# Final output block split into half-row steps, with value loads and mixed-table copies rescheduled at the start of the scan phase

A Trainium2 kernel in raw Bass, reviewed for correctness before it was run.

## The reference

~~~python
import jax, jax.numpy as jnp
from jax import lax
import numpy as np
D_MODEL = 1024
BATCH = 1
SEQ = 256
DEPTH = 1
DEC_BATCH = 1
DEC_SEQ = 2048
PAST_LEN = 512
GRID_W = 64
N_HEADS_GLA = 4
HEAD_DK = 128
HEAD_DV = 256
GLA_KDIM = N_HEADS_GLA * HEAD_DK
GLA_VDIM = N_HEADS_GLA * HEAD_DV
GATE_RANK = 16
GATE_NORM = 16.0
CHUNK = 64
N_FGROUPS = 4
FGROUP_CH = 128
FOURIER_DIM = N_FGROUPS * FGROUP_CH
ROPE_BASE = 10000.0
EPS = 1e-6
IN_DIM = 2 * GLA_KDIM + 2 * GLA_VDIM + 2 * GATE_RANK + 2 * FOURIER_DIM + 2 * D_MODEL
kernel_name = "hybrid_gla_fnet_diffusion_step"
def _rmsnorm(x, g):
    xf = x.astype(jnp.float32)
    xf = xf * lax.rsqrt(jnp.mean(xf * xf, axis=-1, keepdims=True) + EPS)
    return xf.astype(x.dtype) * g
def _grid_rope(n_tokens):
    rows = n_tokens // GRID_W
    r = jnp.repeat(jnp.arange(rows), GRID_W).astype(jnp.float32)
    col = jnp.tile(jnp.arange(GRID_W), rows).astype(jnp.float32)
    n_freq = HEAD_DK // 4
    freqs = ROPE_BASE ** (-jnp.arange(n_freq, dtype=jnp.float32) / n_freq)
    ang = jnp.concatenate([r[:, None] * freqs, col[:, None] * freqs], axis=-1)
    return jnp.cos(ang), jnp.sin(ang)
def _apply_rope(x, cos, sin):
    B, T, H, Dk = x.shape
    nf = Dk // 4
    xr = x.reshape(B, T, H, 2, 2, nf)
    x1, x2 = xr[..., 0, :], xr[..., 1, :]
    c = cos.reshape(T, 2, nf)[None, :, None].astype(x.dtype)
    s = sin.reshape(T, 2, nf)[None, :, None].astype(x.dtype)
    out = jnp.stack([x1 * c - x2 * s, x2 * c + x1 * s], axis=-2)
    return out.reshape(B, T, H, Dk)
def _gla_scan(q, k, v, g, s0):
    B, T, H, Dk = q.shape
    Dv = v.shape[-1]
    n = T // CHUNK
    f32 = jnp.float32
    qc = q.astype(f32).reshape(B, n, CHUNK, H, Dk)
    kc = k.astype(f32).reshape(B, n, CHUNK, H, Dk)
    vc = v.astype(f32).reshape(B, n, CHUNK, H, Dv)
    bc = jnp.cumsum(g.astype(f32).reshape(B, n, CHUNK, H, Dk), axis=2)
    b_last = bc[:, :, -1]
    q_dec = qc * jnp.exp(bc)
    k_inv = kc * jnp.exp(-bc)
    mask = jnp.tril(jnp.ones((CHUNK, CHUNK), dtype=bool))
    scores = jnp.where(mask, jnp.einsum('bnihd,bnjhd->bnhij', q_dec, k_inv), 0.0)
    o_intra = jnp.einsum('bnhij,bnjhe->bnihe', scores, vc)
    k_to_end = kc * jnp.exp(b_last[:, :, None] - bc)
    d_state = jnp.einsum('bnjhd,bnjhe->bnhde', k_to_end, vc)
    decay = jnp.exp(b_last)
    def step(s, inp):
        dec, ds = inp
        return dec[..., None] * s + ds, s
    s_final, s_prev = lax.scan(step, s0.astype(f32),
                               (jnp.moveaxis(decay, 1, 0), jnp.moveaxis(d_state, 1, 0)))
    s_prev = jnp.moveaxis(s_prev, 0, 1)
    o_inter = jnp.einsum('bnihd,bnhde->bnihe', q_dec, s_prev)
    o = (o_intra + o_inter).reshape(B, T, H, Dv)
    return o, s_final
def _layer(x, cond, s_f0, s_b0, rope, w_ada, b_ada, norm_g, w_in, w_af, b_af, w_ab, b_ab,
           gla_norm_g, w_four, w_proj_a, w_proj_b, w_out):
    B, T, _ = x.shape
    ada = jax.nn.silu(cond) @ w_ada + b_ada
    shift, scale, gate = jnp.split(ada, 3, axis=-1)
    h = _rmsnorm(x, norm_g) * (1 + scale[:, None]) + shift[:, None]
    z = h @ w_in
    sizes = (GLA_KDIM, GLA_KDIM, GLA_VDIM, GLA_VDIM, GATE_RANK, GATE_RANK,
             FOURIER_DIM, FOURIER_DIM, D_MODEL, D_MODEL)
    idx = [int(i) for i in np.cumsum(sizes)[:-1]]
    q, k, v, gate_a, r_f, r_b, u, gate_b, mg_a, mg_b = jnp.split(z, idx, axis=-1)
    q = q.reshape(B, T, N_HEADS_GLA, HEAD_DK)
    k = k.reshape(B, T, N_HEADS_GLA, HEAD_DK)
    v = v.reshape(B, T, N_HEADS_GLA, HEAD_DV)
    if rope is not None:
        q = _apply_rope(q, rope[0], rope[1])
        k = _apply_rope(k, rope[0], rope[1])
    q = q * (HEAD_DK ** -0.5)
    g_f = (jax.nn.log_sigmoid((r_f @ w_af + b_af).astype(jnp.float32)) / GATE_NORM).reshape(B, T, N_HEADS_GLA, HEAD_DK)
    g_b = (jax.nn.log_sigmoid((r_b @ w_ab + b_ab).astype(jnp.float32)) / GATE_NORM).reshape(B, T, N_HEADS_GLA, HEAD_DK)
    o_f, s_f = _gla_scan(q, k, v, g_f, s_f0)
    o_b, s_b = _gla_scan(q[:, ::-1], k[:, ::-1], v[:, ::-1], g_b[:, ::-1], s_b0)
    o = (o_f + o_b[:, ::-1]).astype(x.dtype)
    o = _rmsnorm(o, gla_norm_g).reshape(B, T, GLA_VDIM) * jax.nn.silu(gate_a)
    y_a = o @ w_proj_a
    uf = u.reshape(B, T, N_FGROUPS, FGROUP_CH).astype(jnp.float32)
    four = jnp.real(jnp.fft.fft2(uf, axes=(1, 3), norm="ortho")).astype(x.dtype)
    four = jnp.einsum('btgc,gcd->btgd', four, w_four).reshape(B, T, FOURIER_DIM) * jax.nn.silu(gate_b)
    y_b = four @ w_proj_b
    merged = jax.nn.sigmoid(mg_a) * y_a + jax.nn.sigmoid(mg_b) * y_b
    x = x + gate[:, None] * (merged @ w_out)
    return x, s_f, s_b
def setup_inputs(seed: int = 0) -> dict:
    key = jax.random.key(seed)
    ks = jax.random.split(key, 24)
    f32 = jnp.float32
    nrm = lambda k, shape, s: jax.random.normal(k, shape, f32) * s
    st_shape = (DEC_BATCH, DEPTH, N_HEADS_GLA, HEAD_DK, HEAD_DV)
    return {
        "x_prompt": nrm(ks[0], (BATCH, SEQ, D_MODEL), 1.0),
        "x_sample": nrm(ks[1], (DEC_BATCH, DEC_SEQ, D_MODEL), 1.0),
        "state_gla_fwd": nrm(ks[2], st_shape, 1.0),
        "state_gla_bwd": nrm(ks[3], st_shape, 1.0),
        "c": nrm(ks[4], (DEC_BATCH, D_MODEL), 1.0),
        "c_ctx": nrm(ks[5], (D_MODEL,), 1.0),
        "w_ada": nrm(ks[6], (DEPTH, D_MODEL, 3 * D_MODEL), 0.5 * D_MODEL ** -0.5),
        "b_ada": nrm(ks[7], (DEPTH, 3 * D_MODEL), 0.02),
        "norm_g": 1.0 + nrm(ks[8], (DEPTH, D_MODEL), 0.02),
        "w_in": nrm(ks[9], (DEPTH, D_MODEL, IN_DIM), D_MODEL ** -0.5),
        "w_alpha_fwd": nrm(ks[10], (DEPTH, GATE_RANK, GLA_KDIM), GATE_RANK ** -0.5),
        "b_alpha_fwd": nrm(ks[11], (DEPTH, GLA_KDIM), 0.02),
        "w_alpha_bwd": nrm(ks[12], (DEPTH, GATE_RANK, GLA_KDIM), GATE_RANK ** -0.5),
        "b_alpha_bwd": nrm(ks[13], (DEPTH, GLA_KDIM), 0.02),
        "gla_norm_g": 1.0 + nrm(ks[14], (DEPTH, HEAD_DV), 0.02),
        "w_four": nrm(ks[15], (DEPTH, N_FGROUPS, FGROUP_CH, FGROUP_CH), FGROUP_CH ** -0.5),
        "w_proj_a": nrm(ks[16], (DEPTH, GLA_VDIM, D_MODEL), GLA_VDIM ** -0.5),
        "w_proj_b": nrm(ks[17], (DEPTH, FOURIER_DIM, D_MODEL), FOURIER_DIM ** -0.5),
        "w_out": nrm(ks[18], (DEPTH, D_MODEL, D_MODEL), D_MODEL ** -0.5),
        "final_norm_g": 1.0 + nrm(ks[19], (D_MODEL,), 0.02),
    }
def reference(x_prompt, x_sample, state_gla_fwd, state_gla_bwd, c, c_ctx, w_ada, b_ada, norm_g,
              w_in, w_alpha_fwd, b_alpha_fwd, w_alpha_bwd, b_alpha_bwd, gla_norm_g, w_four,
              w_proj_a, w_proj_b, w_out, final_norm_g):
    b_p = x_prompt.shape[0]
    rope = _grid_rope(x_sample.shape[1])
    hp, hs = x_prompt, x_sample
    new_f, new_b = [], []
    for l in range(DEPTH):
        params = (w_ada[l], b_ada[l], norm_g[l], w_in[l], w_alpha_fwd[l], b_alpha_fwd[l],
                  w_alpha_bwd[l], b_alpha_bwd[l], gla_norm_g[l], w_four[l], w_proj_a[l],
                  w_proj_b[l], w_out[l])
        zeros = jnp.zeros((b_p, N_HEADS_GLA, HEAD_DK, HEAD_DV), jnp.float32)
        hp, sf, sb = _layer(hp, c_ctx[None, :], zeros, zeros, None, *params)
        new_f.append(sf.astype(x_prompt.dtype))
        new_b.append(sb.astype(x_prompt.dtype))
        hs, _, _ = _layer(hs, c, state_gla_fwd[:, l], state_gla_bwd[:, l], rope, *params)
    y_prompt = _rmsnorm(hp, final_norm_g)
    y_sample = _rmsnorm(hs, final_norm_g)
    new_state_fwd = jnp.stack(new_f, axis=1)
    new_state_bwd = jnp.stack(new_b, axis=1)
    return (y_prompt, y_sample, new_state_fwd, new_state_bwd)
_drawn_inputs = setup_inputs
def setup_inputs(seed=0):
    import zlib
    import numpy as np
    out = dict(_drawn_inputs(seed))
    spreads = {}
    factors = {'state_gla_fwd': 8.0,
     'state_gla_bwd': 8.0,
     'b_alpha_fwd': 5.591,
     'b_alpha_bwd': 5.597,
     'gla_norm_g': 8.0,
     'final_norm_g': 2.835}
    for name, (base, spread) in spreads.items():
        noise = np.random.default_rng([zlib.crc32(name.encode()), seed]).standard_normal(out[name].shape)
        drawn = base * np.exp(spread * noise) if base else spread * noise
        out[name] = __import__('jax').numpy.asarray(drawn.astype(out[name].dtype))
    for name, factor in factors.items():
        out[name] = (out[name] * factor).astype(out[name].dtype)
    return out
~~~

## The kernel before

This version passed the check below.

Parts that the change does not touch are left out, as marked.

~~~python
from contextlib import ExitStack
import numpy as np
import concourse.bass as bass
from concourse import mybir
F32 = mybir.dt.float32
F32R = mybir.dt.float32r
BF16 = mybir.dt.bfloat16
U32 = mybir.dt.uint32
ALU = mybir.AluOpType
ACT = mybir.ActivationFunctionType
P = 128
D = 1024
KT = D // P
LAT, CTX = 2048, 256
TOK = LAT + CTX
NT = TOK // P
LT = LAT // P
HEADS, DK, DV = 4, 128, 256
BLOCKS = [(0, 512), (512, 512), (1024, 512), (1536, 512), (2048, 256)]
NB = len(BLOCKS)
RANK = 16
GATE_NORM = 16.0
EPS = 1e-6
GROUPS = 4
KA = KT + GROUPS
MB = 256
NM = TOK // MB
NP = 3
BW = 384
PW = 2 * BW
TP = PW // P
HK = KT // 2
PAIRS = ([("qk", 0), ("u", 0), ("v", 0), ("ga", 0), ("qk", 1), ("u", 1), ("v", 1), ("ga", 1),
          ("qk", 2), ("v", 2), ("ga", 2), ("ga", 3), ("qk", 3), ("v", 3), ("gb", 0), ("gb", 1)]
         + [("mg", i) for i in range(8)])
NW = len(PAIRS)
NPROD = 7
RING = 8
GATE_SLOTS = 6
NBANK = 5
GATE_BANK = 5
GATE_WINDOW = 1
X_WINDOW = 18
ADA_WINDOW = 21
LOW_POOL_H = (3, 5)
HALF, QUART, EIGHTH = LAT // 2, LAT // 4, LAT // 8
ZT = 8
ITEMS = [("odd", 3), ("odd", 2), ("odd", 1), ("odd", 0), ("ctx", None), ("even", 3), ("even", 2), ("even", 1), ("even", 0)]
SUMMED = (1, 2, 3, 6)
PLAIN = (0, 4, 5)
C_COND, C_NG, C_BADA, C_GG, C_BAF, C_BAB, C_ALL = 0, 16, 24, 48, 50, 54, 58
K_ID, K_UP, K_DW, K_ALL = 0, 128, 256, 384
def build(nc, io, scratch):
# ... lines 54 to 65 left out
    with ctx:
# ... lines 67 to 77 left out
        def sem(name):
            return ctx.enter_context(nc.semaphore(name))
        bank = [ctx.enter_context(nc.psum_tensor(f"bank{n}", [P, 512], F32)) for n in range(8)]
# ... lines 81 to 166 left out
        KEPT_PLACES = [*range(LT - 1, 0, -1), NT - 1, LT]
        KEPT_STEP = (4, 4, 5, 5, 6, 6, *range(7, NT))
        V_FIRST = 9
# ... lines 170 to 175 left out
        TERMS = [(0, "kept", x) for x in KEPT_PLACES]
        STEP_TERMS = []
# ... lines 178 to 185 left out
        NTERM = len(TERMS)
        NKEPT = len(KEPT_PLACES)
        STEPS = [(head, x) for head in range(HEADS) for x in range(NT)]
# ... lines 189 to 217 left out
        PA_HI = (104448, 112640, 133120, 141312, 149504, 157696, 49152, 71680)
        PA_LO = (108544, 116736, 137216, 145408, 153600, 161792, 165888, 75776)
        pwa = [[place(at[j], f"pwa{j}{q}", [P, KT, P], F32R) for q, at in enumerate((PA_HI, PA_LO))] for j in range(8)]
        pwa_raw = [place(at, f"pwa_raw{j}", [P, KT, P]) for j, at in enumerate(PA_LO)]
        in_a = [[place(at, f"in_a{n}{q}", [P, KT, 512], F32R) for q, at in enumerate(pair_at)]
                for n, pair_at in enumerate(((32768, 88064), (0, 16384)))]
        in_a_raw = [place(at, f"in_a_raw{n}", [P, KT, 512]) for n, at in enumerate((88064, 16384))]
        mg_a = [place(171008 + 4096 * n, f"mg_a{n}", [P, 2, 512]) for n in range(4)]
        me_st = [place(187392 + 2048 * n, f"me_st{n}", [P, 512]) for n in range(4)]
        OW_HI = (55296, 59392, 63488, 67584, 79872, 83968, 120832, 124928)
        OW_LO = (129024, 195584, 199680, 203776, 104448, 108544, 112640, 116736)
        ow = [[place(at[k], f"ow{k}{q}", [P, D], F32R) for q, at in enumerate((OW_HI, OW_LO))] for k in range(KT)]
        ow_raw = [place(at, f"ow_raw{k}", [P, D]) for k, at in enumerate(OW_LO)]
        me_hi = [place(at, f"me_hi{n}", [P, KT, MB], F32R) for n, at in enumerate((0, 32768))]
        me_lo = [place(at, f"me_lo{n}", [P, KT, MB], F32R) for n, at in enumerate((8192, 40960))]
        me_ld = place(16384, "me_ld", [P, KT, MB])
        r5 = Region(kept + 133120)
        fng = r5("fng", [P, D])
        gate_b = r5("gate_b", [P, D])
        res_gate = r5("res_gate", [P, 2, D])
        x_in = r5("x_in", [P, 2, D])
        yt = r5("yt", [P, 2, D])
        junk3 = r5("junk3", [P, D], BF16)
        rms3 = r5("rms3", [P, 2, 2])
        assert r5.at <= kept + 171008
        s_rows = sem("s_rows")
        s_rowt, s_cols, s_silc = sem("s_rowt"), sem("s_cols"), sem("s_silc")
        s_big = [sem(f"s_big{n}") for n in range(4)]
        s_ada, s_adar, s_adat, s_mod = sem("s_ada"), sem("s_adar"), sem("s_adat"), sem("s_mod")
        s_x0 = [sem(f"s_x0{n}") for n in range(2)]
        s_xt0 = sem("s_xt0")
        s_hv0, s_ha0 = sem("s_hv0"), sem("s_ha0")
        s_xl = [sem(f"s_xl{n}") for n in range(2)]
        s_sq, s_var, s_rs, s_xn = sem("s_sq"), sem("s_var"), sem("s_rs"), sem("s_xn")
        s_s, s_hh, s_hl, s_hlp = sem("s_s"), sem("s_hh"), sem("s_hl"), sem("s_hlp")
        s_raw = [sem(f"s_raw{n}") for n in range(2)]
# ... lines 254 to 295 left out
        NTILE = 8 * NB
        BANK_ORDER = (6, 7, 2, 3, 0, 1, 4, 5)
        GATES_B = [len(range(n, NTILE, GATE_SLOTS)) for n in range(GATE_SLOTS)]
        PA_IN_BLOCK = {0: (0,), 1: (1, 2, 3), 2: (4, 5, 6), 4: (7,)}
        FOLDED, MISC_BANK = 18, 6
        Z_BANKS = (0, 1, 4, 5)
        ITEM_BANKS = ((2, 3), (0, 1), (4, 5))
        LAST = NP * NW - 1
        def pair(n):
            return (n // NW, n % NW, *PAIRS[n % NW])
        GROUP = (0, 1, 2, 3, 0, 2, 3)
# ... lines 307 to 309 left out
        H_SUMS = (0, 2, 1, 3, 0, 4, 0)
# ... lines 311 to 324 left out
        W_SUMS = (0, 3, 1, 2, 0, 0, 4)
# ... lines 326 to 369 left out
        X_SQUARES = {(X_WINDOW + s // 2 - 1 + s % 2, (4, 0)[s % 2]): s for s in range(TP)}
        X_MEANS = {(w, j + 1): s for (w, j), s in X_SQUARES.items()}
        X_SCALED = {(w, j + 2): s for (w, j), s in X_SQUARES.items()}
# ... lines 373 to 405 left out
        FOLDS = [13] * 4 + [17] * 4 + [11] * 2 + [21] * 4 + [24] * 4
# ... lines 407 to 419 left out
        def tile_bank(n):
            return bank[BANK_ORDER[n % 8]]
        def out_bank(slot, u, h):
            return bank[BANK_ORDER[4 * slot + 2 * u + h]]
        def dif_home(i):
# ... lines 425 to 436 left out
        def _(sp):
# ... lines 438 to 479 left out
            sp.dma_start(walp_raw[:, :, :], io["w_alpha"]).then_inc(s_wal, 16)
            def store_pair(n):
                p, w, kind, i = pair(n)
                t0 = p * PW
# ... lines 484 to 512 left out
            for p in range(NP):
                for w in range(NW):
# ... lines 515 to 565 left out
                    if p + 1 == NP and w == ADA_WINDOW + 2:
                        sp.wait_ge(s_grst, 32)
                        for d, name in ((1, "state_bwd"), (0, "state_fwd")):
                            sp.dma_start(s0[:, d, :, :], io[name].rearrange("h p c -> p h c")).then_inc(s_s0, 16)
            sp.wait_ge(s_p, NPROD * (LAST + 1))
            n_v = NW * (NP - 1) + max(w for w in range(NW) if PAIRS[w][0] == "v")
            for n in (n_v, n_v + 1):
# ... lines 573 to 585 left out
            def load_queries(head):
                n, d = head % 2, kept_way(head)
                sp.dma_start(kk[n][:, 1 - d, :], qk_dec[4 + head, :, 1 - d]).then_inc(s_ql[n], 16)
                sp.dma_start(qd[n][:, :, :], qk_dec[head]).then_inc(s_ql[n], 16)
            def load_mixed(g):
                sp.dma_start(uf[:, g, :], u_dram[g]).then_inc(s_big[g], 16)
            def load_gates(head):
                sp.dma_start(ga_ld[head % 2][:, :, :], ga_dram[2 * head:2 * head + 2].rearrange("e p n -> p e n")
                             ).then_inc(s_gl[head % 2], 16)
            def store_state(head, d):
                sp.dma_start(io[("new_fwd", "new_bwd")[d]][head], fin[:, head % 2, d, :]).then_inc(s_fst, 16)
            sp.dma_start(v_ld[0][:, 12:16, :], v_dram[0, :, 12:16]).then_inc(s_v12, 16)
            store_pair(LAST)
            load_values(0, 0, 12)
            load_values(0, 16, NT)
            load_queries(0)
            load_gates(0)
            for n in range(2):
                sp.wait_ge(s_ost[n], 16 * stored_before(LAST + 1 + (LAST + 1 + n) % 2))
            sp.wait_ge(s_ql[0], 32)
            load_keys(1)
            load_first_values(1)
            sp.wait_ge(s_pu, NKEPT)
            store_state(0, kept_way(0))
            for head in range(HEADS):
                for b in range(NB):
                    t0, n = head_tokens(head, b)
                    if b == NB - 1 and head + 2 <= HEADS:
# ... lines 614 to 703 left out
            for m in range(NTILE):
# ... lines 705 to 725 left out
                elif b == NB - 1 and j == 3:
                    sp.dma_start(fng[:, :], io["final_norm_g"].to_broadcast([P, D])).then_inc(s_rows, 16)
                    sp.dma_start(gate_b[:, :], io["b_gate"].to_broadcast([P, D])).then_inc(s_rows, 16)
                    for r in range(2):
                        sp.dma_start(res_gate[:, r, :], gate_dram[r:r + 1].to_broadcast([P, D])).then_inc(s_rows, 16)
                elif b == NB - 1 and j == 5:
                    for u in range(2):
                        sp.dma_start(x_in[:, u, :], io["x"][u * P:u * P + P, :]).then_inc(s_xin[u], 16)
            def load_me(b):
                sp.dma_start(me_ld[:, :, :], (me_dram[:, :, 0:MB] if isinstance(b, int) else me_dram[:, :, bass.ds(b * MB, MB)]
                                              ).rearrange("k p n -> p k n")).then_inc(s_mel, 16)
            for s in range(4):
                sp.wait_ge(s_mest[s], 16 * (GATES_B[s] + NTILE // 4))
            def out_block(b, final):
                if not final:
                    sp.wait_ge(s_ml, b + 1)
                    load_me(b + 1)
                for u in range(2):
                    if not final:
                        sp.wait_ge(s_add, 2 * b + u + 1)
                        sp.dma_start(x_in[:, u, :], io["x"][bass.ds((2 * b + u + 2) * P, P), :]).then_inc(s_xin[u], 16)
                for u in range(2):
                    sp.wait_ge(s_yn, 2 * b + u + 1)
                    y = io["y"][bass.ds((2 * b + u) * P, P), :] if not final else io["y"][(2 * b + u) * P:(2 * b + u + 1) * P, :]
                    sp.dma_start(y, yt[:, u, :]).then_inc(s_yst[u], 16)
            with sp.Fori(0, NM // 2) as i:
                for u in range(2):
                    out_block(2 * i + u, False)
            out_block(NM - 1, True)
            for u in range(2):
                sp.wait_ge(s_yst[u], 16 * NM)
        QUARTERS = [slice(q, q + PW // 4) for q in range(0, PW, PW // 4)]
        @block.gpsimd
        def _(pool):
            pool.memset(minus_half[:, :], -0.5).then_inc(s_rs, 1)
            def inverse_root(done, s, width):
                pool.tensor_tensor(rs[:, s:s + width], rs[:, s:s + width], minus_half[:, 0:width], ALU.pow).then_inc(done, 1)
            def sum_parts(out, a, b, op):
                for k in range(0, HK, 2):
                    ins = pool.tensor_tensor(out[:, k:k + 2, :], a[:, k:k + 2, :], b[:, k:k + 2, :], op)
                ins.then_inc(s_s, 1)
            def first_sum():
                sum_parts(s1, h32[:, 1, 0:HK, :], h32[:, 1, HK:KT, :], ALU.add)
            def sum_inputs(p):
                a11, a21 = h32[:, 0, 0:HK, :], h32[:, 1, 0:HK, :]
# ... lines 771 to 872 left out
            def above_middle(i):
# ... lines 874 to 883 left out
                elif kind == "even":
                    for h in range(2):
                        y, x = even_out(g, h)[1], d[:, EIGHTH * h + 1 - h:EIGHTH * h + EIGHTH]
                        for c in (slice(0, P), slice(P, EIGHTH - 1 + h)):
                            ins = pool.tensor_tensor(y[:, c], x[:, c], y[:, c], ALU.mult)
                else:
                    y = ym[:, :, LAT + P + 1:TOK][:, :, ::-1]
                    for n in range(GROUPS):
                        ins = pool.tensor_tensor(y[:, n, :], d[:, P * n + 1:P * n + P], y[:, n, :], ALU.mult)
                ins.then_inc(s_fp, 1)
            for i in range(len(ITEMS)):
                above_middle(i)
            for m in range(NTILE):
                b, j, t0, n = tile(m)
                s = m % 4
                if m >= 4:
                    pool.wait_ge(s_mest[s], 16 * (GATES_B[s] + m // 4))
                pool.wait_ge(s_yg, NTILE + m + 1)
                pool.tensor_tensor(me_st[s][:, 0:n], mg_a[s][:, 0, 0:n], mg_a[s][:, 1, 0:n], ALU.add).then_inc(s_me, 1)
            def add_block(b):
                for u in range(2):
                    pool.wait_ge(s_xin[u], 16 * (b + 1))
                    pool.wait_ge(s_og3, 2 * b + u + 1)
                    pool.tensor_tensor(yt[:, u, :], yt[:, u, :], x_in[:, u, :], ALU.add).then_inc(s_add, 1)
            with pool.Fori(0, NM // 2) as i:
                for u in range(2):
                    add_block(2 * i + u)
            add_block(NM - 1)
        @block.scalar
        def _(act):
            act.wait_ge(s_cols, 1)
            act.activation(silc[:, :, :], cols[:, C_COND:C_COND + 2 * KT].rearrange("p (s k) -> p s k", s=2),
                           ACT.Silu).then_inc(s_silc, 1)
            def squares(tile, s, done, before):
                for half in range(2):
                    if before + half:
                        act.wait_ge(done, before + half)
                    act.activation(junk[:, :], tile[:, 512 * half:512 * half + 512], ACT.Square,
                                   accum_out=ssq[:, half, s:s + 1]).then_inc(done, 1)
            for s in range(TP):
                act.wait_ge(s_x0[s // 3], 16 if s < 3 else 48)
                squares(x_tiles[s], s, s_sq, 2 * s)
            def high_weights(n, j):
                if n > LAST or j not in splits(n):
                    return
                m = NPROD * n + j
# ... lines 930 to 979 left out
            def gate_logs(p, w, i):
# ... lines 981 to 985 left out
                act.wait_ge(s_g, k + 1)
                act.activation(soft[:, :], src, ACT.Abs, bias=cols[:, C_BAF + at:C_BAF + at + 1]).then_inc(s_gc, 1)
                act.activation(src, src, ACT.Relu, scale=-1.0, bias=nbal[:, at:at + 1])
                act.wait_ge(s_gc, k + 1)
                act.activation(soft[:, :], soft[:, :], ACT.Exp, scale=-1.0).then_inc(s_exp, 1)
                act.wait_ge(s_exp, g + 1)
                act.activation(soft[:, :], soft[:, :], ACT.Ln, bias=1.0).then_inc(s_ln, 1)
            def decays(p, i):
                h, d, b = gate_unit(i)
# ... lines 995 to 1045 left out
            for p in range(NP):
                for w in range(NW):
# ... lines 1048 to 1050 left out
                    for j in range(NPROD):
# ... lines 1052 to 1084 left out
                        if p + 1 < NP and (w, j) in X_SQUARES:
                            s = X_SQUARES[w, j]
                            act.wait_ge(s_xl[s % 2], 16 * ((TP * p + s) // 2 + 1))
                            squares(x_st[s % 2], s, s_sq, 2 * (TP * (p + 1) + s))
                        if final:
                            if j:
                                high_input(p + 1, j - 1)
                            if j + 1 == NPROD:
                                high_input(p + 1, j)
            function(LAST)
            act.preload_act_table_set("natural_log_exp_and_others")
            act.wait_ge(s_tf, 3)
            act.activation(fac[:, :, :, :], tf[:, :, :, :], ACT.Exp, scale=-1.0 / GATE_NORM).then_inc(s_fac, 1)
            act.activation(mid_e[:, :, :, :].rearrange("p d h c -> p (d h) c"), mid[:, :, :], ACT.Exp, scale=-1.0 / GATE_NORM).then_inc(s_fac, 1)
            for n in range(2):
                act.wait_ge(s_g, len(use_number) + n + 1)
                act.activation(cw[:, 2 * n:2 * n + 2, :, :], bank[(7, 3)[n]][:, :].rearrange("p (g r c) -> p g r c", g=2, r=2),
                               ACT.Copy).then_inc(s_gc, 1)
            def k_out(g):
                if g < NTERM:
                    act.wait_ge(s_ds, max(g - 1, 0))
                    act.wait_ge(s_tr, g + 1)
                    act.activation(kin[:, g % 2, :], bank[turn_bank(g)][:, 0:P], ACT.Copy).then_inc(s_kin, 1)
            def scale_queries(s):
                head, x = STEPS[s]
                c = chunk_at(head, x)
                if x == 0:
                    act.wait_ge(s_ql[head % 2], 32 * (head // 2 + 1))
                for d, done in ((0, s_qf), (1, s_qb)):
                    if before(d, c) is not None:
                        act.wait_ge(s_o, max(s - 1, 0))
                        act.activation(qs[:, d, s % 2, :], qd[head % 2][:, d, c * P:c * P + P], ACT.Copy,
                                       scale=fac[:, d, head, before(d, c):before(d, c) + 1]).then_inc(done, 1)
            for g in range(NKEPT + 1):
                k_out(g)
            act.wait_ge(s_ost[1], 16 * stored_before(LAST + 2))
            scale_queries(0)
            k_out(run_term(0) + 1)
            for s in range(len(STEPS)):
                others = kept_terms(s)
                if s + 1 < len(STEPS):
                    scale_queries(s + 1)
                if others:
                    k_out(others[0] + 1)
                o = bank[2 + s % 2][:, 0:DV]
                if s:
                    act.wait_ge(s_on, s)
                act.wait_ge(s_o, s + 1)
                act.activation(junk2[:, :], o, ACT.Square, accum_out=rms[:, 0:1]).then_inc(s_sq2, 1)
                for g in others[1:]:
                    k_out(g + 1)
                if s + 1 < len(STEPS) and run_term(s + 1) is not None:
                    k_out(run_term(s + 1) + 1)
                act.wait_ge(s_sq2, s + 1)
                act.activation(rms[:, 1:2], rms[:, 0:1], ACT.Ln, scale=1.0 / DV, bias=EPS).then_inc(s_ln2, 1)
                act.wait_ge(s_ln2, s + 1)
                act.activation(rms[:, 1:2], rms[:, 1:2], ACT.Exp, scale=-0.5).then_inc(s_rs2, 1)
                if s:
                    act.wait_ge(s_ot, s - 1)
                act.wait_ge(s_rs2, s + 1)
                act.activation(on[:, s % 2, :], o, ACT.Copy, scale=rms[:, 1:2]).then_inc(s_on, 1)
            act.wait_ge(s_tab_e, 16)
            act.activation(tab_e[0][:, :, :, :], tab_e_raw[:, :, :, :], ACT.Copy).then_inc(s_pwh, 1)
# ... lines 1148 to 1160 left out
            for c, scale in enumerate((LAT * P, CTX * P)):
                for s in range(2):
                    act.activation(am[:, c, s, :], bank[MISC_BANK][:, 8 * c:8 * c + 8].rearrange("p (g z) -> p g z", z=2)[:, :, 0],
                                   ACT.Copy, scale=(1 - 2 * s) / float(np.sqrt(scale))).then_inc(s_am, 1)
            def even_part(i):
                kind, g = ITEMS[i]
# ... lines 1167 to 1183 left out
                ins.then_inc(s_es, 1)
            def high(slot, out, src, value, done):
                act.wait_ge(slot, value)
                act.activation(out, src, ACT.Copy).then_inc(done, 1)
            def high_fourier(b, g):
# ... lines 1189 to 1200 left out
            def high_gla(b):
                t0, n = BLOCKS[b]
                for q in range(4):
                    k = slice(2 * q, 2 * q + 2)
                    high(s_og[q // 2], in_a[b % 2][0][:, k, 0:n], in_a_raw[b % 2][:, k, 0:n], 16 * (b + 1), s_aih)
            def high_ow(k):
# ... lines 1207 to 1217 left out
                for j in PA_IN_BLOCK.get(b, ()):
                    high(s_wr[j % 4], pwa[j][0][:, :, :], pwa_raw[j][:, :, :], 16 * (j // 4 + 1), s_pwh)
            for b in range(NB):
                if b + 1 < NB:
                    high_gla(b + 1)
                if b == 2:
                    for k in range(4):
                        high_ow(k)
                elif b == NB - 1:
                    high(s_mel, me_hi[0][:, :, :], me_ld[:, :, :], 16, s_mh)
                    for k in range(4, KT):
                        high_ow(k)
            def root_block(b, slot, final):
                if not final:
                    act.wait_ge(s_out, 2 * b)
                    act.wait_ge(s_y, 2 * NTILE)
                    high(s_mel, me_hi[1 - slot][:, :, :], me_ld[:, :, :], 16 * (b + 2), s_mh)
                for u in range(2):
                    e = 2 * b + u
                    act.wait_ge(s_add, e + 1)
                    act.wait_ge(s_rt3, 3 * e)
                    act.wait_ge(s_yn, 2 * b)
                    act.activation(junk3[:, :], yt[:, u, :], ACT.Square, accum_out=rms3[:, u, 0:1]).then_inc(s_rt3, 1)
                    act.wait_ge(s_rt3, 3 * e + 1)
                    act.activation(rms3[:, u, 1:2], rms3[:, u, 0:1], ACT.Ln, scale=1.0 / D, bias=EPS).then_inc(s_rt3, 1)
                    act.wait_ge(s_rt3, 3 * e + 2)
                    act.activation(rms3[:, u, 1:2], rms3[:, u, 1:2], ACT.Exp, scale=-0.5).then_inc(s_rt3, 1)
            with act.Fori(0, NM // 2) as i:
                for u in range(2):
                    root_block(2 * i + u, u, False)
            root_block(NM - 1, 0, True)
        @block.vector
        def _(dve):
            dve.wait_ge(s_rowt, 1)
            dve.tensor_copy(cols[:, 0:C_ALL], bank[7][:, 0:C_ALL]).then_inc(s_cols, 1)
            dve.wait_ge(s_cols, 1)
            dve.tensor_scalar(nbal[:, :], cols[:, C_BAF:C_ALL], -1.0, None, ALU.mult).then_inc(s_cols, 1)
            def adarow_copy(n):
                dve.wait_ge(s_ada, n + 1)
                dve.tensor_copy(adarow[:, n * 512:(n + 1) * 512], bank[6 + n % 2][0:2, :]).then_inc(s_adar, 1)
            for n in range(2):
                adarow_copy(n)
            dve.wait_ge(s_sq, 2 * TP)
            dve.tensor_tensor(rs[:, :], ssq[:, 0, :], ssq[:, 1, :], ALU.add).then_inc(s_xn, 1)
            dve.wait_ge(s_xn, 1)
            dve.tensor_scalar(rs[:, :], rs[:, :], 1.0 / D, EPS, ALU.mult, ALU.add).then_inc(s_var, 1)
            dve.wait_ge(s_rs, 2)
            for s in range(TP):
                dve.tensor_scalar(x_tiles[s], x_tiles[s], rs[:, s:s + 1], None, ALU.mult).then_inc(s_xn, 1)
            def low_weights(n, j):
                if n > LAST or j not in splits(n):
                    return
                dve.wait_ge(s_whi, split_count(n, j))
# ... lines 1271 to 1297 left out
            def add_product(n, step):
# ... lines 1299 to 1320 left out
                dve.wait_ge(s_p, NPROD * n + product + 1)
                dve.tensor_tensor(out, group_bank(n, g), other, ALU.add).then_inc(s_d, 1)
            def gate_sums(p, i):
                h, d, b = gate_unit(i)
# ... lines 1325 to 1365 left out
            dve.tensor_tensor(modu[:, 0, :, :], modu[:, 0, :, :],
                              cols[:, C_NG:C_NG + KT].unsqueeze(1).to_broadcast([P, 2, KT]), ALU.mult).then_inc(s_mod, 1)
            dve.wait_ge(s_mod, 2)
            for e in range(1, 2 * KT, 2):
                b, kt = X0_ORDER[e]
                dve.wait_ge(s_xt0, e + 1)
                dve.tensor_scalar(h32[:, b, kt, :], bank[e % 6][:, 0:BW], modu[:, 0, 0, kt:kt + 1],
                                  modu[:, 1, 0, kt:kt + 1], ALU.mult, ALU.add).then_inc(s_hv0, 1)
            dve.wait_ge(s_ha0, KT)
            dve.wait_ge(s_hv0, KT)
# ... lines 1376 to 1396 left out
            def square_mean(e, s):
                dve.wait_ge(s_sq, 2 * TP + 2 * e + 2)
                dve.wait_ge(s_xn, TP + 1 + 3 * e)
                dve.tensor_tensor(rs[:, s:s + 1], ssq[:, 0, s:s + 1], ssq[:, 1, s:s + 1], ALU.add).then_inc(s_xn, 1)
                dve.wait_ge(s_xn, TP + 1 + 3 * e + 1)
                dve.tensor_scalar(rs[:, s:s + 1], rs[:, s:s + 1], 1.0 / D, EPS, ALU.mult, ALU.add).then_inc(s_var, 1)
            def scale_tokens(e, s):
                dve.wait_ge(s_rs, e + 3)
                dve.tensor_scalar(x_st[s % 2][:, :], x_st[s % 2][:, :], rs[:, s:s + 1], None, ALU.mult).then_inc(s_xn, 2)
            for p in range(NP):
                for w in range(NW):
# ... lines 1408 to 1447 left out
            add_product(LAST, 4)
            dve.wait_ge(s_ost[0], 16 * stored_before(LAST + 1))
            dve.wait_ge(s_p, NPROD * (LAST + 1))
            md = mid[:, :, :].rearrange("p (d h) c -> p d h c", d=2)
            dve.tensor_tensor(tf[:, :, :, :].rearrange("p d h c -> p (d h) c"), last[:, :, :], mid[:, :, :],
# ... lines 1453 to 1494 left out
            def combine_backward(s):
                if s > 1:
                    dve.wait_ge(s_o, s - 1)
                dve.wait_ge(s_sc, s + 1)
                dve.tensor_tensor(comb[:, s % 2, :], bank[s % 2][:, P:2 * P], diag2, ALU.mult).then_inc(s_cb1, 1)
                dve.wait_ge(s_cb1, s + 1)
            def combine_forward(s):
# ... lines 1502 to 1518 left out
            for g in range(NKEPT):
                update(g)
            dve.wait_ge(s_ost[1], 16 * stored_before(LAST + 2))
            combine_backward(0)
            dve.memset(pad[:, :], 0.0)
# ... lines 1524 to 1559 left out
            def combine(i):
# ... lines 1561 to 1566 left out
                dve.wait_ge(s_es, i + 1)
                dve.tensor_tensor(s[:, :], sines[:, :], cosines[:, :], ALU.add).then_inc(s_sd, 1)
                final = i + 1 == len(ITEMS)
                if not final:
# ... lines 1571 to 1587 left out
            def middle():
                dve.wait_ge(s_zm, FOLDED + 2)
                dve.wait_ge(s_am, 5)
                src = bank[MISC_BANK][:, 16:32].rearrange("p (c g z) -> p c g z", c=2, z=2)[:, :, :, 0]
                dve.tensor_tensor(xt, src, am[:, :, 0, :], ALU.add).then_inc(s_am, 1)
                dve.wait_ge(s_am, 6)
                dve.wait_ge(s_gb, 16 * GROUPS)
                for c, at in enumerate((HALF, LAT + P)):
                    dve.tensor_tensor(ym[:, :, at], xt[:, c, :], ym[:, :, at], ALU.mult).then_inc(s_fo, 1)
            for i in range(len(ITEMS)):
                combine(i)
# ... lines 1599 to 1612 left out
            for m in range(NTILE):
# ... lines 1614 to 1616 left out
                mg = mg_b[m % GATE_SLOTS][:, 0:n]
                dve.tensor_tensor(mg, tile_bank(m)[:, 0:n], mg, ALU.mult).then_inc(s_yg, 1)
                if j == 3 and b + 1 < NB:
                    for g in range(GROUPS):
# ... lines 1621 to 1627 left out
            for m in range(NTILE):
# ... lines 1629 to 1632 left out
                mg = mg_a[s][:, 0, 0:n]
                dve.tensor_tensor(mg, tile_bank(NTILE + m)[:, 0:n], mg, ALU.mult).then_inc(s_yg, 1)
                if 2 <= j < 6 and b + 1 < NB:
                    low_gla(b + 1, j - 2)
# ... lines 1637 to 1644 left out
            for r in range(2):
                ins = dve.tensor_tensor(res_gate[:, r, :], res_gate[:, r, :], gate_b[:, :], ALU.add)
            ins.then_inc(s_gate, 1)
            dve.wait_ge(s_gate, 1)
            def finish_block(b, slot, final):
                if not final:
                    low(me_lo[1 - slot][:, :, :], me_ld[:, :, :], me_hi[1 - slot][:, :, :], s_mh, b + 2, s_ml)
                for u in range(2):
                    dve.wait_ge(s_yst[u], 16 * b)
                    dve.wait_ge(s_out, 2 * b + u + 1)
                    for h in range(2):
                        sl = slice(512 * h, 512 * h + 512)
                        ins = dve.tensor_tensor(yt[:, u, sl], out_bank(slot, u, h)[:, :], res_gate[:, int(final), sl], ALU.mult)
                    ins.then_inc(s_og3, 1)
                for u in range(2):
                    dve.wait_ge(s_rt3, 3 * (2 * b + u + 1))
                    dve.scalar_tensor_tensor(yt[:, u, :], yt[:, u, :], rms3[:, u, 1:2], fng[:, :], ALU.mult, ALU.mult
                                             ).then_inc(s_yn, 1)
            with dve.Fori(0, NM // 2) as i:
                for u in range(2):
                    finish_block(2 * i + u, u, False)
            finish_block(NM - 1, 0, True)
        @block.tensor
        def _(pe):
            pe.wait_ge(s_rows, 16 * 8)
            pe.transpose(bank[7][:, 0:C_ALL], rows[:, :], ident[0:C_ALL, 0:C_ALL]).then_inc(s_rowt, 1)
            pe.wait_ge(s_silc, 1)
            def ada_row(out, w, landed, value=16):
                pe.wait_ge(landed, value)
                for k in range(KT):
                    ins = pe.matmul(out[0:2, :], silc[:, :, k], w[:, k, :], start=(k == 0), stop=(k == KT - 1))
                return ins
            def turn_x0(e):
                b, kt = X0_ORDER[e]
# ... lines 1679 to 1784 left out
            for p in range(NP):
                for w in range(NW):
                    uses = window_uses(p, w)
                    for j in range(NPROD):
                        product(p, w, j)
                        for u in uses[j]:
                            use(p, w, u)
            pe.wait_ge(s_c11, LAST + 1)
            pe.wait_ge(s_d, quads_done(LAST))
            pe.wait_ge(s_gc, len(use_number))
            pe.wait_ge(s_u, 32)
# ... lines 1796 to 1989 left out
            LAG = 2
            for j in range(8 + LAG):
                if j < 8:
                    free_bank(j)
                    pe.wait_ge(s_pwl, 2 + j // 2 + 1)
                    second_branch(j, (3, 2, 1), True)
                if j >= LAG:
                    second_branch(j - LAG, (0,), False).then_inc(s_y, 1)
            for m in range(8, NTILE):
                free_bank(m)
                second_branch(m, range(GROUPS), True).then_inc(s_y, 1)
            for m in range(NTILE):
                b, j, t0, n = tile(m)
                free_bank(NTILE + m)
                if b == 0:
                    pe.wait_ge(s_pwl, 6 + j + 1)
                out = tile_bank(NTILE + m)[:, 0:n]
                for k in range(KT):
                    if j == 0 and k % 2 == 0:
                        pe.wait_ge(s_ail, 4 * b + k // 2 + 1)
                    for p, (x, y) in enumerate(((0, 0), (0, 1), (1, 0))):
                        ins = pe.matmul(out, pwa[j][x][:, k, :], in_a[b % 2][y][:, k, 0:n], start=(k == 0 and p == 0),
                                        stop=(k == KT - 1 and p == 2))
                ins.then_inc(s_y, 1)
            def out_tiles(b, slot, early=False):
                pe.wait_ge(s_ml, b + 1)
                for u in range(2):
                    if not early:
                        pe.wait_ge(s_og3, 2 * b + u - 3)
                    for h in range(2):
                        if early:
                            pe.wait_ge(s_yg, 2 * NTILE - 8 + 4 * slot + 2 * u + h + 1)
                        ins = split_product(out_bank(slot, u, h)[:, :],
                                            [((me_hi[slot][:, k, u * P:u * P + P], me_lo[slot][:, k, u * P:u * P + P]),
                                              tuple(ow[k][q][:, 512 * h:512 * h + 512] for q in range(2)))
                                             for k in range(KT)], KT, s_owl if early and slot == u == h == 0 else None)
                    ins.then_inc(s_out, 1)
            out_tiles(0, 0, early=True)
            out_tiles(1, 1, early=True)
            with pe.Fori(1, NM // 2) as i:
                for u in range(2):
                    out_tiles(2 * i + u, u)
            out_tiles(NM - 1, 0)
    return nc
def constants():
    c = np.zeros((P, K_ALL), np.float32)
    c[:, K_ID:K_ID + P] = np.eye(P)
    c[:, K_UP:K_UP + P] = np.triu(np.ones((P, P)), 1)
    c[:, K_DW:K_DW + P] = 1 + np.eye(P)
    return c
CHANNELS = np.arange(DK).reshape(2, 2, DK // 4).transpose(1, 0, 2).ravel()
def rope_tables():
    f = DK // 4
    freqs = np.float32(10000.0) ** (-np.arange(f, dtype=np.float32) / f)
    t = np.arange(LAT)
    out = np.zeros((P, 2, TOK), np.float32)
    out[:, 0, LAT:] = 1
    for a, at in enumerate((t // 64, t % 64)):
        ang = freqs[:, None] * at[None].astype(np.float32)
        for half in range(2):
            rows = slice(64 * half + 32 * a, 64 * half + 32 * a + 32)
            out[rows, 0, :LAT] = np.cos(ang)
            out[rows, 1, :LAT] = np.sin(ang) * (1 if half else -1)
# ... lines 2053 to 2070 left out
def layout(a):
# ... lines 2072 to 2084 left out
    return {
# ... lines 2086 to 2098 left out
        "w_alpha": np.tile(np.concatenate([alpha("fwd", 0), alpha("bwd", 4)]), (4, 1, 1)),
    }
OUTS = {"y": (TOK, D), "new_fwd": (HEADS, DK, DV), "new_bwd": (HEADS, DK, DV)}
def kernel(**inputs):
# ... lines 2103 to 2106 left out
    io = {k[3:]: nc.dram_tensor(k, v.shape, mybir.dt.from_np(v.dtype), kind="ExternalInput").ap() for k, v in arrays.items()}
    for k, shape in OUTS.items():
        io[k] = nc.dram_tensor(k, shape, F32, kind="ExternalOutput").ap()
    build(nc, io, lambda name, shape: nc.dram_tensor(name, shape, F32, kind="Internal").ap())
# ... lines 2111 to 2114 left out
~~~

## The change

The change shortens the tail of the kernel. The second token tile of the last output block is handled in 512-column halves, with VectorE scaling each half and adding its residual, and ScalarE summing the squares by halves, so that this work overlaps the last matmuls and the store. At the start of the scan phase, the value loads are issued ahead of the last pair's store. The two copies of the mixed Fourier weights are slotted between the first key copies, so that neither delays the recurrence.

~~~diff
--- before.py
+++ after.py
@@ -237,9 +237,9 @@
         res_gate = r5("res_gate", [P, 2, D])
         x_in = r5("x_in", [P, 2, D])
         yt = r5("yt", [P, 2, D])
         junk3 = r5("junk3", [P, D], BF16)
-        rms3 = r5("rms3", [P, 2, 2])
+        rms3 = r5("rms3", [P, 2, 3])
         assert r5.at <= kept + 171008
         s_rows = sem("s_rows")
         s_rowt, s_cols, s_silc = sem("s_rowt"), sem("s_cols"), sem("s_silc")
         s_big = [sem(f"s_big{n}") for n in range(4)]
@@ -594,11 +594,11 @@
                              ).then_inc(s_gl[head % 2], 16)
             def store_state(head, d):
                 sp.dma_start(io[("new_fwd", "new_bwd")[d]][head], fin[:, head % 2, d, :]).then_inc(s_fst, 16)
             sp.dma_start(v_ld[0][:, 12:16, :], v_dram[0, :, 12:16]).then_inc(s_v12, 16)
-            store_pair(LAST)
             load_values(0, 0, 12)
             load_values(0, 16, NT)
+            store_pair(LAST)
             load_queries(0)
             load_gates(0)
             for n in range(2):
                 sp.wait_ge(s_ost[n], 16 * stored_before(LAST + 1 + (LAST + 1 + n) % 2))
@@ -744,17 +744,23 @@
                     if not final:
                         sp.wait_ge(s_add, 2 * b + u + 1)
                         sp.dma_start(x_in[:, u, :], io["x"][bass.ds((2 * b + u + 2) * P, P), :]).then_inc(s_xin[u], 16)
                 for u in range(2):
+                    if final and u:
+                        for h in range(2):
+                            sl = slice(512 * h, 512 * h + 512)
+                            sp.wait_ge(s_yn, 2 * b + 2 + h)
+                            sp.dma_start(io["y"][(2 * b + 1) * P:(2 * b + 2) * P, sl], yt[:, 1, sl]).then_inc(s_yst[1], 16)
+                        return
                     sp.wait_ge(s_yn, 2 * b + u + 1)
                     y = io["y"][bass.ds((2 * b + u) * P, P), :] if not final else io["y"][(2 * b + u) * P:(2 * b + u + 1) * P, :]
                     sp.dma_start(y, yt[:, u, :]).then_inc(s_yst[u], 16)
             with sp.Fori(0, NM // 2) as i:
                 for u in range(2):
                     out_block(2 * i + u, False)
             out_block(NM - 1, True)
             for u in range(2):
-                sp.wait_ge(s_yst[u], 16 * NM)
+                sp.wait_ge(s_yst[u], 16 * (NM + u))
         QUARTERS = [slice(q, q + PW // 4) for q in range(0, PW, PW // 4)]
         @block.gpsimd
         def _(pool):
             pool.memset(minus_half[:, :], -0.5).then_inc(s_rs, 1)
@@ -907,9 +913,11 @@
                     pool.tensor_tensor(yt[:, u, :], yt[:, u, :], x_in[:, u, :], ALU.add).then_inc(s_add, 1)
             with pool.Fori(0, NM // 2) as i:
                 for u in range(2):
                     add_block(2 * i + u)
-            add_block(NM - 1)
+            pool.wait_ge(s_xin[0], 16 * NM)
+            pool.wait_ge(s_og3, 2 * NM - 1)
+            pool.tensor_tensor(yt[:, 0, :], yt[:, 0, :], x_in[:, 0, :], ALU.add).then_inc(s_add, 1)
         @block.scalar
         def _(act):
             act.wait_ge(s_cols, 1)
             act.activation(silc[:, :, :], cols[:, C_COND:C_COND + 2 * KT].rearrange("p (s k) -> p s k", s=2),
@@ -1095,9 +1103,9 @@
             act.preload_act_table_set("natural_log_exp_and_others")
             act.wait_ge(s_tf, 3)
             act.activation(fac[:, :, :, :], tf[:, :, :, :], ACT.Exp, scale=-1.0 / GATE_NORM).then_inc(s_fac, 1)
             act.activation(mid_e[:, :, :, :].rearrange("p d h c -> p (d h) c"), mid[:, :, :], ACT.Exp, scale=-1.0 / GATE_NORM).then_inc(s_fac, 1)
-            for n in range(2):
+            def copy_mixed(n):
                 act.wait_ge(s_g, len(use_number) + n + 1)
                 act.activation(cw[:, 2 * n:2 * n + 2, :, :], bank[(7, 3)[n]][:, :].rearrange("p (g r c) -> p g r c", g=2, r=2),
                                ACT.Copy).then_inc(s_gc, 1)
             def k_out(g):
@@ -1116,8 +1124,10 @@
                         act.activation(qs[:, d, s % 2, :], qd[head % 2][:, d, c * P:c * P + P], ACT.Copy,
                                        scale=fac[:, d, head, before(d, c):before(d, c) + 1]).then_inc(done, 1)
             for g in range(NKEPT + 1):
                 k_out(g)
+                if g in (4, 8):
+                    copy_mixed(g // 4 - 1)
             act.wait_ge(s_ost[1], 16 * stored_before(LAST + 2))
             scale_queries(0)
             k_out(run_term(0) + 1)
             for s in range(len(STEPS)):
@@ -1226,14 +1236,30 @@
                 elif b == NB - 1:
                     high(s_mel, me_hi[0][:, :, :], me_ld[:, :, :], 16, s_mh)
                     for k in range(4, KT):
                         high_ow(k)
+            def root_halves(b):
+                e = 2 * b + 1
+                act.wait_ge(s_rt3, 3 * e)
+                act.wait_ge(s_yn, 2 * b)
+                for h, at in enumerate((0, 2)):
+                    act.wait_ge(s_add, e + 1 + h)
+                    if h:
+                        act.wait_ge(s_rt3, 3 * e + 1)
+                    act.activation(junk3[:, 512 * h:512 * h + 512], yt[:, 1, 512 * h:512 * h + 512], ACT.Square,
+                                   accum_out=rms3[:, 1, at:at + 1]).then_inc(s_rt3, 1)
+                act.wait_ge(s_rt3, 3 * e + 2)
+                act.activation(rms3[:, 1, 0:1], rms3[:, 1, 0:1], ACT.Identity, bias=rms3[:, 1, 2:3]).then_inc(s_rt3, 1)
+                act.wait_ge(s_rt3, 3 * e + 3)
+                act.activation(rms3[:, 1, 1:2], rms3[:, 1, 0:1], ACT.Ln, scale=1.0 / D, bias=EPS).then_inc(s_rt3, 1)
+                act.wait_ge(s_rt3, 3 * e + 4)
+                act.activation(rms3[:, 1, 1:2], rms3[:, 1, 1:2], ACT.Exp, scale=-0.5).then_inc(s_rt3, 1)
             def root_block(b, slot, final):
                 if not final:
                     act.wait_ge(s_out, 2 * b)
                     act.wait_ge(s_y, 2 * NTILE)
                     high(s_mel, me_hi[1 - slot][:, :, :], me_ld[:, :, :], 16 * (b + 2), s_mh)
-                for u in range(2):
+                for u in range(1 if final else 2):
                     e = 2 * b + u
                     act.wait_ge(s_add, e + 1)
                     act.wait_ge(s_rt3, 3 * e)
                     act.wait_ge(s_yn, 2 * b)
@@ -1245,8 +1271,9 @@
             with act.Fori(0, NM // 2) as i:
                 for u in range(2):
                     root_block(2 * i + u, u, False)
             root_block(NM - 1, 0, True)
+            root_halves(NM - 1)
         @block.vector
         def _(dve):
             dve.wait_ge(s_rowt, 1)
             dve.tensor_copy(cols[:, 0:C_ALL], bank[7][:, 0:C_ALL]).then_inc(s_cols, 1)
@@ -1662,9 +1689,30 @@
                                              ).then_inc(s_yn, 1)
             with dve.Fori(0, NM // 2) as i:
                 for u in range(2):
                     finish_block(2 * i + u, u, False)
-            finish_block(NM - 1, 0, True)
+            def scale_half(h):
+                e, sl = 2 * NM - 1, slice(512 * h, 512 * h + 512)
+                dve.wait_ge(s_out, e + 1 + h)
+                dve.tensor_tensor(yt[:, 1, sl], out_bank(0, 1, h)[:, :], res_gate[:, 1, sl], ALU.mult).then_inc(s_og3, 1)
+                dve.wait_ge(s_og3, e + 1 + h)
+                dve.tensor_tensor(yt[:, 1, sl], yt[:, 1, sl], x_in[:, 1, sl], ALU.add).then_inc(s_add, 1)
+            for u in range(2):
+                dve.wait_ge(s_yst[u], 16 * (NM - 1))
+            dve.wait_ge(s_out, 2 * NM - 1)
+            for h in range(2):
+                sl = slice(512 * h, 512 * h + 512)
+                ins = dve.tensor_tensor(yt[:, 0, sl], out_bank(0, 0, h)[:, :], res_gate[:, 1, sl], ALU.mult)
+            ins.then_inc(s_og3, 1)
+            dve.wait_ge(s_xin[1], 16 * NM)
+            scale_half(0)
+            dve.wait_ge(s_rt3, 3 * (2 * NM - 1))
+            dve.scalar_tensor_tensor(yt[:, 0, :], yt[:, 0, :], rms3[:, 0, 1:2], fng[:, :], ALU.mult, ALU.mult).then_inc(s_yn, 1)
+            scale_half(1)
+            dve.wait_ge(s_rt3, 3 * (2 * NM - 1) + 5)
+            for h in range(2):
+                sl = slice(512 * h, 512 * h + 512)
+                dve.scalar_tensor_tensor(yt[:, 1, sl], yt[:, 1, sl], rms3[:, 1, 1:2], fng[:, sl], ALU.mult, ALU.mult).then_inc(s_yn, 1)
         @block.tensor
         def _(pe):
             pe.wait_ge(s_rows, 16 * 8)
             pe.transpose(bank[7][:, 0:C_ALL], rows[:, :], ident[0:C_ALL, 0:C_ALL]).then_inc(s_rowt, 1)
@@ -2010,9 +2058,9 @@
                     for p, (x, y) in enumerate(((0, 0), (0, 1), (1, 0))):
                         ins = pe.matmul(out, pwa[j][x][:, k, :], in_a[b % 2][y][:, k, 0:n], start=(k == 0 and p == 0),
                                         stop=(k == KT - 1 and p == 2))
                 ins.then_inc(s_y, 1)
-            def out_tiles(b, slot, early=False):
+            def out_tiles(b, slot, early=False, final=False):
                 pe.wait_ge(s_ml, b + 1)
                 for u in range(2):
                     if not early:
                         pe.wait_ge(s_og3, 2 * b + u - 3)
@@ -2022,15 +2070,17 @@
                         ins = split_product(out_bank(slot, u, h)[:, :],
                                             [((me_hi[slot][:, k, u * P:u * P + P], me_lo[slot][:, k, u * P:u * P + P]),
                                               tuple(ow[k][q][:, 512 * h:512 * h + 512] for q in range(2)))
                                              for k in range(KT)], KT, s_owl if early and slot == u == h == 0 else None)
+                        if final and u and h == 0:
+                            ins.then_inc(s_out, 1)
                     ins.then_inc(s_out, 1)
             out_tiles(0, 0, early=True)
             out_tiles(1, 1, early=True)
             with pe.Fori(1, NM // 2) as i:
                 for u in range(2):
                     out_tiles(2 * i + u, u)
-            out_tiles(NM - 1, 0)
+            out_tiles(NM - 1, 0, final=True)
     return nc
 def constants():
     c = np.zeros((P, K_ALL), np.float32)
     c[:, K_ID:K_ID + P] = np.eye(P)
~~~

## The check

The check is the build for the chip, then a run in the instruction-level simulator with its race detector on. The run must end, and the outputs must be finite and agree with the reference within bounds. The ways it can end:

A. it passes
B. a data race: two accesses to the same memory (SBUF, PSUM or DRAM) that nothing orders, a PSUM bank conflict among them
C. a semaphore race: a wait that different increments can meet, or an increment or clear that is not ordered with a wait and can change what the wait sees
D. deadlock or hang: instructions wait on each other for ever, whether the build finds the cycle, the simulator stops, or the run times out
E. NaN or inf turns up in an output or on the way
F. wrong values: finite, but they differ from the reference by more than the check allows
G. a read of memory that was never written or still holds another tile's data, or an access out of bounds
H. the build refuses the kernel: no space, an operand or instruction that the hardware rules do not allow, or a check of the builder such as low-precision accumulation
I. the chip stops the program with an error

## The review, before the run

`NM` is 9. The loops handle blocks 0..7 and the straight-line tail handles block 8, with tiles e = 16 (u = 0) and e = 17 (u = 1).

**s_out and PSUM.** After the loops s_out is 16. The final `out_tiles` adds one for u = 0, one for u = 1, h = 0, and one for h = 1, giving 17, 18 and 19. DVE waits for 17 (`2 * NM - 1`), then 18 and 19 (`e + 1 + h`). While DVE reads `out_bank(0, 1, 0)` (bank 2), PE writes `out_bank(0, 1, 1)` (bank 3), so the banks differ. PE's `s_og3` waits of 13 and 14 protect block 6's use of the slot. Safe.

**s_og3.** Only DVE increments it: 16, then 17, 18, 19. Pool waits for 17, and `scale_half` waits for 18 and 19 between its multiply and its add. Safe.

**s_rt3.** It is 48 after block 7 and 51 after u = 0. `root_halves` raises it 52 (square), 53 (square), 54 (Identity), 55 (Ln), 56 (Exp). Its waits are 51, 52, 53, 54, 55, and DVE waits for `3 * 17 + 5 = 56`. Safe.

**s_yn, s_yst, s_xin.** s_yn goes 17, 18, 19 and SP waits for exactly those. s_yst[1] ends at 160, matching `16 * (NM + u)`, and s_yst[0] ends at 144. DVE waits for 128 on both before overwriting `yt`, so block 7's stores have landed. s_xin reaches 144 on both slots. Safe.

**Memory and numerics.** `rms3` grows to 24 bytes. Region r5 then ends at about kept + 167960, under its limit of kept + 171008. The two partial sums have separate columns and are combined by Identity with a pointer bias, which matches the full-row mean. `res_gate[:, 1]` is the right row for block 8. Safe.

**s_add: the place that deserves the least trust.** Previously Pool made every increment. Now Pool makes 16 in the loop plus one for `yt[:, 0, :]`, and DVE makes two in `scale_half` through `.then_inc(s_add, 1)`. ScalarE's `root_block(NM - 1, 0, True)` waits `act.wait_ge(s_add, e + 1)`, which is 17, and means Pool's add of tile 16.

DVE's first-half add can supply that same 17th increment. DVE raises s_og3 to 17, waits for `s_xin[1]` at 144, for s_out at 18 and for its own s_og3 at 18, then adds. None of these depends on Pool's add of tile 16. The `x_in[:, 1, :]` load was issued after s_add reached 16, and PE's final tile waits for s_og3 only up to 14. DVE never waits on s_add.

If Pool is late, s_add goes 16 to 17 on DVE's increment. ScalarE then squares `yt[:, 0, :]` while Pool is still writing it. The error can cascade: s_rt3 reaches 51, DVE rescales `yt[:, 0, :]`, and `scale_half(1)` can supply the 18 that `root_halves` expects. In ordinary timing Pool probably wins, because DVE must wait for another half tile of matmuls. Nothing enforces that, however, and a detector that asks which increments can meet a wait should object. In other places the kernel gives two engines separate counters, such as DVE's `s_hv0` and ScalarE's `s_ha0`.

Earlier s_add waits are unaffected: SP's largest is 16, and DVE's increments are ordered after it through s_xin[1].

**Early reorderings.** `load_values(0, 0, 12)` and `load_values(0, 16, NT)` no longer follow the waits inside `store_pair(LAST)`. They still follow `s_p` at its full count and the waits on stored value pairs. If `v_ld[0]` overlapped a buffer that DVE or ScalarE still uses for the last pair, this would be a data race; the placement is not shown. The `copy_mixed` calls after g = 4 and g = 8 hold banks 7 and 3 longer. That is a hazard only if PE work that can run before those copies needs those banks. PE never needed a key copy before the mixed products, so the s_g wait itself cannot lock. Both are secondary risks.

Chances: A 0.13, B 0.13, C 0.65, D 0.05, E 0.01, F 0.01, G 0.01, H 0.01, I 0.00.

Forecast: C.

## The result

The version failed with a semaphore race.

~~~text
SemaphoreRace: DVE (I-12029) increments semaphore 253:s_add from 17 to 18 and is not ordered after Activation (I-7556)'s wait for it >= 17, which can be met by Pool (I-2918) (incremented it to 17) and also by this update: on hardware the wait may pass after either.
~~~

## The repair

A later version passed the same check. Against the failing version:

~~~diff
--- before.py
+++ after.py
@@ -1236,19 +1236,19 @@
                 elif b == NB - 1:
                     high(s_mel, me_hi[0][:, :, :], me_ld[:, :, :], 16, s_mh)
                     for k in range(4, KT):
                         high_ow(k)
             def root_halves(b):
                 e = 2 * b + 1
                 act.wait_ge(s_rt3, 3 * e)
                 act.wait_ge(s_yn, 2 * b)
                 for h, at in enumerate((0, 2)):
-                    act.wait_ge(s_add, e + 1 + h)
+                    act.wait_ge(s_og3, e + 2 + 2 * h)
                     if h:
                         act.wait_ge(s_rt3, 3 * e + 1)
                     act.activation(junk3[:, 512 * h:512 * h + 512], yt[:, 1, 512 * h:512 * h + 512], ACT.Square,
                                    accum_out=rms3[:, 1, at:at + 1]).then_inc(s_rt3, 1)
                 act.wait_ge(s_rt3, 3 * e + 2)
                 act.activation(rms3[:, 1, 0:1], rms3[:, 1, 0:1], ACT.Identity, bias=rms3[:, 1, 2:3]).then_inc(s_rt3, 1)
                 act.wait_ge(s_rt3, 3 * e + 3)
                 act.activation(rms3[:, 1, 1:2], rms3[:, 1, 0:1], ACT.Ln, scale=1.0 / D, bias=EPS).then_inc(s_rt3, 1)
                 act.wait_ge(s_rt3, 3 * e + 4)
@@ -1688,20 +1688,20 @@
                     dve.scalar_tensor_tensor(yt[:, u, :], yt[:, u, :], rms3[:, u, 1:2], fng[:, :], ALU.mult, ALU.mult
                                              ).then_inc(s_yn, 1)
             with dve.Fori(0, NM // 2) as i:
                 for u in range(2):
                     finish_block(2 * i + u, u, False)
             def scale_half(h):
                 e, sl = 2 * NM - 1, slice(512 * h, 512 * h + 512)
                 dve.wait_ge(s_out, e + 1 + h)
                 dve.tensor_tensor(yt[:, 1, sl], out_bank(0, 1, h)[:, :], res_gate[:, 1, sl], ALU.mult).then_inc(s_og3, 1)
-                dve.wait_ge(s_og3, e + 1 + h)
-                dve.tensor_tensor(yt[:, 1, sl], yt[:, 1, sl], x_in[:, 1, sl], ALU.add).then_inc(s_add, 1)
+                dve.wait_ge(s_og3, e + 1 + 2 * h)
+                dve.tensor_tensor(yt[:, 1, sl], yt[:, 1, sl], x_in[:, 1, sl], ALU.add).then_inc(s_og3, 1)
             for u in range(2):
                 dve.wait_ge(s_yst[u], 16 * (NM - 1))
             dve.wait_ge(s_out, 2 * NM - 1)
             for h in range(2):
                 sl = slice(512 * h, 512 * h + 512)
                 ins = dve.tensor_tensor(yt[:, 0, sl], out_bank(0, 0, h)[:, :], res_gate[:, 1, sl], ALU.mult)
             ins.then_inc(s_og3, 1)
             dve.wait_ge(s_xin[1], 16 * NM)
             scale_half(0)
~~~

## Which parts matter

Each of these was run through the same check:

- only the part of the repair at lines 1245 to 1245 (from `act.wait_ge(s_add, e + 1 + h)`) of the failing version: failed with a semaphore race, as before
- only the part of the repair at lines 1697 to 1698 (from `dve.wait_ge(s_og3, e + 1 + h)`) of the failing version: deadlocked ("DeadlockException: Deadlock detected! / simulate(): machine quiescent with 9 timeline(s) still parked — deadlock: /   core 0 I-12037: parked on SemWait { wait: SyncWait { sync_type: semaphore, id: 254, ant_name: Some("s_rt3"), wait_mode: sem_ge_imm, wait_value: Some(56), wait_reg: None }, receive_overhead_ns: 7 }")

## Why

**The lines.** `s_add` counts finished residual additions. `NM` is 9, so Pool's loop brings it to 16 and one Pool instruction adds `x_in[:, 0, :]` for the first tile of block 8. The change also made DVE increment it twice, through `.then_inc(s_add, 1)` in `scale_half`. ScalarE reads the count in `root_block(NM - 1, 0, True)`. There e is 16, so `act.wait_ge(s_add, e + 1)` waits for 17 and is meant to stand for Pool's addition.

**Why another increment fits.** Pool's addition waits for `s_xin[0]` at 144 and `s_og3` at 17. DVE's addition in `scale_half(0)` waits for `s_xin[1]` at 144, `s_out` at 18 and `s_og3` at 18. DVE's own multiplies supply `s_og3`, and PE supplies `s_out`. Nothing in this chain includes Pool's addition or ScalarE's wait, so either addition may be the 17th increment.

**The message.** In the run Pool came first and brought the count to 17. DVE then took it from 17 to 18. This is DVE's first increment of `s_add`, so it belongs to `scale_half(0)`. ScalarE's `>= 17` can only be the wait above, because its loop waits end at 16 and `root_halves` waits for 18 and 19. DVE's update is not ordered after that wait, so the wait might pass after either update.

DVE's second increment is ordered after that wait. It follows `dve.wait_ge(s_rt3, 3 * (2 * NM - 1))`, that is 51, which ScalarE reaches only after its wait for 17. The waits for 18 and 19 protect their data in any order: DVE's two increments come in order, so any two of the three that have happened include the one from `scale_half(0)`, and 19 needs all three.

**What removes it.** The cure is `.then_inc(s_og3, 1)` on DVE's addition, which leaves Pool as the only writer of `s_add`. After 16, `s_og3` now goes 17 (u = 0 multiply), 18 and 19 (half 0 multiply, add), 20 and 21 (half 1). All come from DVE. `dve.wait_ge(s_og3, e + 1 + 2 * h)` gives 18 and 20, each half's multiply. `act.wait_ge(s_og3, e + 2 + 2 * h)` gives 19 and 21, each half's addition. Pool's wait for 17 and PE's last waits for 13 and 14 keep their meaning. Each of ScalarE's waits now names one addition, so this is a real ordering and not just a quieter check.

**What the part runs show.** Line 1245 alone failed with a semaphore race as before, because DVE still incremented `s_add`. That version could not have finished in any case: its `s_og3` stops at 19 and ScalarE waits for 21.

Lines 1697 to 1698 alone removed the race and deadlocked. In code order, ScalarE passes `root_block` and reaches `root_halves`, where `act.wait_ge(s_add, e + 1 + h)` still wants 18. No instruction is left to raise `s_add` above 17, so `s_rt3` stays at 51. DVE, after `scale_half(1)`, waits for `s_rt3` at 56, as the tool reports. That ScalarE is among the nine parked timelines is inferred from the code. Both parts are therefore needed: the DVE lines cure the race and line 1245 follows the moved count.

**Not separated.** Line 1698 without 1697 was not run. With the old `e + 1 + h`, half 1's wait for 19 would already be met by half 0's addition and would not cover its own multiply.

**Unrelated.** The repair leaves the moved value loads, `copy_mixed`, the split store with its `s_yst` total, the widened `rms3` and PE's extra `s_out` increment as they were, and that version passed.

## On a chip

It could do harm: the Trainium skill ("Trainium Architecture — The Big Picture") says that engines run in parallel and synchronise only through semaphores, and by the code a late Pool would let ScalarE square, and then DVE rescale, `yt[:, 0, :]` while Pool is still adding to it, giving wrong values in that output tile with no error from the semaphore. In the simulated run Pool came first, and DVE has another half tile of matmuls to wait for, so a bad order may be rare; how often it would happen is not shown.

## The review in hindsight

The review forecast C and named the cause exactly. The deciding step was "DVE's first-half add can supply that same 17th increment", followed by listing the conditions before that addition and finding Pool's addition in none of them. It also noted that Pool probably wins in time and did not let that close the matter, which is how the run went.

One detail is weaker than it sounds. The review adds that `scale_half(1)` "can supply the 18 that `root_halves` expects". That is so, but DVE's two additions are in order, so a count of 18 always includes the half 0 addition that this wait protects. Only the wait for 17 endangers data, which makes the cascade a consequence of that one wait and not a second hole.

The secondary suspicions about the moved value loads and the mixed-weight copies were rightly kept low; the repaired version contains both and passed.

## What to carry to other kernels

When work moves from one engine to another and keeps the same counting semaphore, list all writers of that semaphore and ask, for each waited value, which increments could be the one that reaches it. Where nothing orders those increments among themselves, check whether the count can be reached without the event that the wait stands for. When a count moves to another semaphore, recheck the number of every wait on both: here half of the repair left the race, and the other half left a wait that could never be met.
